# A change to a kernel

A Trainium2 kernel in raw Bass. Each change is traced through the code before it is run; then its result is given, and at the end why.

## The inputs

From the reference program:

~~~python
D_MODEL = 1024
BATCH = 1
SEQ = 512
DEPTH = 1
N_HEADS = 8
HEAD_DIM = 64
ATTN_WIDTH = N_HEADS * HEAD_DIM
MOBA_BLOCK = 256
MOBA_TOPK = 3
Q_CHUNK = 128
POOL_WINDOWS = (2, 4, 8, 16)
N_POOL_GROUPS = len(POOL_WINDOWS)
POOL_WIDTH = D_MODEL // 2
POOL_GROUP_IN = POOL_WIDTH // N_POOL_GROUPS
POOL_GROUP_OUT = D_MODEL // N_POOL_GROUPS
N_BRANCHES = 2
IN_PROJ_WIDTH = 3 * ATTN_WIDTH + POOL_WIDTH + N_BRANCHES * D_MODEL
N_EXPERT_GROUPS = 4
EXPERTS_PER_GROUP = 8
N_EXPERTS = N_EXPERT_GROUPS * EXPERTS_PER_GROUP
TOP_K_INNER = 2
EXPERT_HIDDEN = 256
N_ADA = 6
EPS = 1e-6
kernel_name = "hybrid_moba_pool_hiermoe_adaln"
_drawn_inputs = setup_inputs
def setup_inputs(seed: int = 0) -> dict:
    key = jax.random.key(seed)
    ks = jax.random.split(key, 24)
    f32 = jnp.float32
    L, D = DEPTH, D_MODEL
    def nrm(k, shape, s):
        return jax.random.normal(k, shape, f32) * s
    return {
        "x": nrm(ks[0], (BATCH, SEQ, D), 1.0),
        "c": nrm(ks[1], (BATCH, D), 1.0),
        "w_ada": nrm(ks[2], (L, D, N_ADA * D), 0.5 * D ** -0.5),
        "b_ada": nrm(ks[3], (L, N_ADA * D), 0.01),
        "norm1": 1.0 + nrm(ks[4], (L, D), 0.05),
        "w_in": nrm(ks[5], (L, D, IN_PROJ_WIDTH), D ** -0.5),
        "q_norm": 1.0 + nrm(ks[6], (L, HEAD_DIM), 0.05),
        "k_norm": 1.0 + nrm(ks[7], (L, HEAD_DIM), 0.05),
        "w_attn_up": nrm(ks[8], (L, ATTN_WIDTH, D), ATTN_WIDTH ** -0.5),
        "w_pool": nrm(ks[9], (L, N_POOL_GROUPS, POOL_GROUP_IN, POOL_GROUP_OUT), POOL_GROUP_IN ** -0.5),
        "pool_scale": 1.0 + nrm(ks[10], (L, D), 0.1),
        "w_out": nrm(ks[11], (L, D, D), D ** -0.5),
        "norm2": 1.0 + nrm(ks[12], (L, D), 0.05),
        "w_router_g": nrm(ks[13], (L, D, N_EXPERT_GROUPS), D ** -0.5),
        "b_router_g": nrm(ks[14], (L, N_EXPERT_GROUPS), 0.01),
        "w_router_e": nrm(ks[15], (L, D, N_EXPERTS), D ** -0.5),
        "b_router_e": nrm(ks[16], (L, N_EXPERTS), 0.01),
        "w1": nrm(ks[17], (L, N_EXPERT_GROUPS, EXPERTS_PER_GROUP, D, EXPERT_HIDDEN), D ** -0.5),
        "w3": nrm(ks[18], (L, N_EXPERT_GROUPS, EXPERTS_PER_GROUP, D, EXPERT_HIDDEN), D ** -0.5),
        "w2": nrm(ks[19], (L, N_EXPERT_GROUPS, EXPERTS_PER_GROUP, EXPERT_HIDDEN, D), EXPERT_HIDDEN ** -0.5),
    }
def setup_inputs(seed=0):
    import zlib
    import numpy as np
    out = dict(_drawn_inputs(seed))
    spreads = {}
    factors = {'b_ada': 4.5,
     'norm1': 5.324,
     'q_norm': 8.0,
     'k_norm': 8.0,
     'pool_scale': 3.319,
     'norm2': 3.939,
     'b_router_g': 8.0,
     'b_router_e': 8.0}
    for name, (base, spread) in spreads.items():
        noise = np.random.default_rng([zlib.crc32(name.encode()), seed]).standard_normal(out[name].shape)
        drawn = base * np.exp(spread * noise) if base else spread * noise
        out[name] = __import__('jax').numpy.asarray(drawn.astype(out[name].dtype))
    for name, factor in factors.items():
        out[name] = (out[name] * factor).astype(out[name].dtype)
    return out
~~~

## The kernel

This version passes the check below. Parts that the changes do not touch are left out, as marked.

~~~python
from contextlib import ExitStack
import concourse.bass as bass
from concourse import mybir
F32 = mybir.dt.float32
F32R = mybir.dt.float32r
BF16 = mybir.dt.bfloat16
I32 = mybir.dt.int32
ALU = mybir.AluOpType
ACT = mybir.ActivationFunctionType
AX = mybir.AxisListType
P = 128
T, D = 512, 1024
TT, KT = T // P, D // P
# ... lines 14 to 27 left out
CH = 512
# ... lines 29 to 32 left out
def hybrid_trunk(nc, x, c, w_ada, b_ada, norm1, w_in, q_norm, k_norm, w_attn_up, w_pool, pool_scale, w_out,
# ... lines 34 to 45 left out
    mod_d = nc.dram_tensor("mod_scratch", (2, D), F32).ap()
# ... lines 47 to 49 left out
    with ctx:
# ... lines 51 to 54 left out
        bank = ctx.enter_context(nc.psum_tensor("bank", [P, 8, CH], F32))
# ... lines 56 to 66 left out
        acc = sb("acc", [P, 2, D])
        probs = sb("probs", [P, 2, 2, CH])
        ident = sb("ident", [P, P])
        ones = sb("ones", [P, P])
# ... lines 71 to 77 left out
        cols = sb("cols", [P, 12, KT])
# ... lines 79 to 82 left out
        cth = cols[:, 10, :]
# ... lines 84 to 102 left out
        cH = nc.alloc_sbuf_tensor_at("w_in_chunk_high", [P, KT, CH], F32R, offset=late_at + 4 * 8192)
        cL = nc.alloc_sbuf_tensor_at("w_in_chunk_low", [P, KT, CH], F32R, offset=arena_at + 4 * 14336)
        mH = nc.alloc_sbuf_tensor_at("merged_high", [P, KT, T], F32R, offset=arena_at + 4 * 12288)
        mL = nc.alloc_sbuf_tensor_at("merged_low", [P, KT, T], F32R, offset=late_at + 4 * 8192)
        oL = nc.alloc_sbuf_tensor_at("w_out_low", [P, 2, KT, CH], F32R, offset=late_at)
        oH0 = nc.alloc_sbuf_tensor_at("w_out_high_0", [P, KT, CH], F32R, offset=arena_at + 4 * 8192)
        oH1a = nc.alloc_sbuf_tensor_at("w_out_high_1a", [P, KT // 2, CH], F32R, offset=arena_at + 4 * 6144)
        oH1b = nc.alloc_sbuf_tensor_at("w_out_high_1b", [P, KT // 2, CH], F32R, offset=arena_at + 4 * 16384)
# ... lines 111 to 139 left out
        rows = [acc[:, v, 0:CH] for v in range(2)]
# ... lines 141 to 158 left out
        mod_rows = route[:, 0:CH]
        mod_cols = cols[:, 10:12, :]
        absb = carve(PR, 0, 2, CH)
# ... lines 162 to 175 left out
        sm = ones[:, :]
# ... lines 177 to 179 left out
        RT = acc[:, :, :].rearrange("p a b -> p (a b)")
# ... lines 181 to 188 left out
                return carve(base, used[0] - n, *shape)
            return take
        work = worker(RT, 2 * D)
        lg = work(TT, NG + E)
        geq, goh, gdif, gexp, gpen = (work(TT, NG) for _ in range(5))
        gbest, gscore, gsum, best1, best2, score1, edif = (work(TT) for _ in range(7))
        em, eq1, maskf, rm = (work(TT, E) for _ in range(4))
        maskm, oh2b = (work(TT * E // 2).bitcast(BF16).rearrange("p (t e) -> p t e", t=TT) for _ in range(2))
        tok1, tokg = (work(PAIRS) for _ in range(2))
        work = worker(route[:, :], ROUTE)
        oh1, oh2, rk = (work(TT, E) for _ in range(3))
        cnt = work(E)
        nx = [work(E) for _ in range(3)]
        xsum = st[:, 0:2 * MAXB].rearrange("p (h b) -> p h b", h=2)
        posf = work(2, TT)
        xcmp = carve(g1b[:, :], 768, E // 2, MAXB)
# ... lines 205 to 214 stand in the diff
        IN = [k for k in CHUNKS if k[0] == "in"]
        UNITS = 4 * len(IN)
        U_K, U_V, U_P, U_GP, U_GA = 4, 8, 12, 16, 24
        def slot_of(k):
            return SLOT[at[k]]
        def turn_of(k):
            return SLOT[:at[k] + 1].count(slot_of(k))
        STEPS = HP * TT
        slot_loaded = [sem(f"slot_loaded{i}") for i in range(5)]
        x_loaded = [sem(f"x_loaded{i}") for i in range(TT)]
        c_loaded = sem("c_loaded")
        c_silu = sem("c_silu")
        small_loaded = sem("small_loaded")
        late_loaded = sem("late_loaded")
        cact_ready = sem("cact_ready")
        silu_ready = sem("silu_ready")
# ... lines 231 to 242 left out
        ada_used = sem("ada_used")
# ... lines 244 to 250 left out
        mod_cols_moved = sem("mod_cols_moved")
        mod_stored = sem("mod_stored")
# ... lines 253 to 282 left out
        side_done = sem("side_done")
        side_drained = sem("side_drained")
# ... lines 285 to 357 left out
            eng.wait_ge(xtab_ready, 1)
            return eng.value_load(xtab[0:1, MAXB:MAXB + 1], min_val=0, max_val=MAXB)
        def overflow_blocks(eng, n, body, before=None, after=None):
            with eng.If(n > 0):
                if before:
                    before()
                with eng.Fori(0, n) as b:
                    body(b)
                if after:
                    after()
        def all_experts(step, before_last=None, near_end=None):
            for n in range(E):
                if n == E - RING and before_last:
                    before_last()
                if n == E - 1 and near_end:
                    near_end()
                step(n)
# ... lines 375 to 382 stand in the diff
            return 7 if n < FIRST_A or (n - FIRST_A) % 2 == 0 else 6
        def unit_weights(u):
            w = slot[slot_of(IN[u // 4])].rearrange("p (k n) -> p k n", k=KT)
            return w[:, :, P * (u % 4):P * (u % 4 + 1)]
        def drained(eng, u):
            if u < U_V:
                eng.wait_ge(unit_drained_dve, u + 1)
            else:
                eng.wait_ge(unit_drained_act, u - U_V + 1)
        @block.sync
        def _(sp):
            sp.dma_start(cols[:, C_, :], c.rearrange("b (p k) -> (b p) k", k=KT)).then_inc(c_loaded, 16)
            for n, k in enumerate(CHUNKS):
                if n == 1:
                    for t in range(TT):
                        sp.dma_start(xs[:, t, :], x_v[t]).then_inc(x_loaded[t], 16)
                if n >= 4:
                    before = [m for m in range(n) if SLOT[m] == SLOT[n]]
# ... lines 401 to 413 left out
                    else:
                        sp.wait_ge(ada_used, ADA.index(old) + 1)
                if k == ("out", 1):
                    sp.wait_ge(unit_done, UNITS)
                if k[0] == "ada":
                    src = ada_v[:, 4 * k[2]:4 * k[2] + 4, D * k[1]:D * (k[1] + 1)]
                    dst = slot[SLOT[n]].rearrange("p (k n) -> p k n", k=4)
# ... lines 421 to 423 left out
                elif k[0] == "in":
                    src = win_v[:, :, CH * k[1]:CH * (k[1] + 1)]
                    dst = slot[SLOT[n]].rearrange("p (k n) -> p k n", k=KT)
                elif k[0] == "up":
                    src = wup_v
                    dst = slot[SLOT[n]].rearrange("p (k n) -> p k n", k=HP)
                else:
                    src = wout_v[:, :, CH * k[1]:CH * (k[1] + 1)]
                    dst = slot[SLOT[n]].rearrange("p (k n) -> p k n", k=KT)
                sp.dma_start(dst, src).then_inc(slot_loaded[SLOT[n]], 16)
            sp.wait_ge(side_drained, len(SIDE))
# ... lines 435 to 502 left out
            for n in range(2 * TT):
                t, w = n % TT, slice(CH * (n // TT), CH * (n // TT + 1))
# ... lines 505 to 508 left out
        def _(pe):
            mm = nc.tensor.matmul
# ... lines 511 to 517 left out
            def unit_half(u, h):
# ... lines 519 to 528 left out
                for k in range(4 * h, 4 * h + 4):
# ... lines 530 to 535 left out
                    if u < U_K:
                        last = mm(bank[:, u % 2, :], hT[:, k, m:m + P], w[:, k, :], start=k == 0, stop=k == 7)
                        if u == U_K - 1 and k < KT - 1:
                            last.then_inc(hT_used, 1)
                    elif u < U_P:
                        mm(bank[:, u % 2, :], hH[:, k, m:m + P], cH[:, k, :], start=k == 0, stop=False)
                        mm(bank[:, u % 2, :], hH[:, k, m:m + P], cL[:, k, :], start=False, stop=False)
                        last = mm(bank[:, u % 2, :], hL[:, k, m:m + P], cH[:, k, :], start=False, stop=k == 7)
                        if u == U_V - 1 and k < KT - 1:
                            last.then_inc(cH_used, 1)
                    else:
                        b = u % 2
                        mm(bank[:, b, :], wH[:, b, k, :], hH[:, k, :], start=k == 0, stop=False)
                        mm(bank[:, b, :], wH[:, b, k, :], hL[:, k, :], start=False, stop=False)
                        last = mm(bank[:, b, :], wL[:, b, k, :], hH[:, k, :], start=False, stop=k == 7)
# ... lines 551 to 560 left out
            def scores(a):
# ... lines 562 to 567 left out
                for h in range(2):
                    r = slice(HD * h, HD * (h + 1))
                    mm(bank[:, 2 + h, 0:n], qT[r, j, P * qt:P * (qt + 1)], kT[r, j, 0:n], start=True, stop=True)
                for h in range(2):
                    last = mm(bank[:, 2 + h, P * qt:n], identb[:, :], maskb[:, :], start=False, stop=True,
# ... lines 573 to 584 left out
            def pv(a):
# ... lines 586 to 591 left out
                q = slice(P * (a % 4), P * (a % 4) + P)
                for kt in range(qt + 1):
                    for h in range(2):
                        last = mm(bank[HD * h:HD * (h + 1), 6, q], vt[:, kt, P * j + HD * h:P * j + HD * (h + 1)],
                                  PT[:, a % 2, h, kt, :], start=kt == 0, stop=kt == qt)
                last.then_inc(attn_ready, 1)
            def side(*k):
                n = side_no[k]
                b = side_bank(n)
                if n > FIRST_A + 1:
                    pe.wait_ge(side_drained, n - 1)
                elif n == FIRST_A + 1:
                    pe.wait_ge(attn_drained, STEPS)
                elif n > 0:
                    pe.wait_ge(side_drained, n)
                if k[0] in ("g1", "g2"):
                    pe.wait_ge(ada_used, 2 if k[0] == "g1" else 8)
                    last = mm(bank[:, b, :], ones[:, :], acc[:, k[0] == "g2", CH * k[1]:CH * (k[1] + 1)],
                              start=True, stop=True)
                elif k[0] == "B":
                    m = k[1]
                    pe.wait_ge(pooled, m // 2 + 1)
                    if m == 0:
                        pe.wait_ge(late_loaded, 16 * LATE)
                    last = mm(bank[:, b, :], pw[:, m // 2, P * (m % 2):P * (m % 2) + P], pT[:, m // 2, :],
                              start=True, stop=True)
                elif k[0] == "cols":
                    pe.wait_ge(ada_used, 6)
                    for v in range(2):
                        for h in range(2):
                            r = 64 * v + 32 * h
                            last = mm(bank[r:r + 32, b, :], ones[:, 0:32], acc[:, v, CH * h:CH * (h + 1)],
                                      start=True, stop=True, tile_position=(0, r))
                else:
                    m = k[1]
                    if m == 0:
                        pe.wait_ge(side_drained, n)
                        chunk_here(("up",))
                        pe.wait_ge(attn_drained, STEPS)
                    wu = slot[slot_of(("up",))].rearrange("p (k n) -> p k n", k=HP)
                    for kk in range(HP):
                        last = mm(bank[:, b, :], wu[:, kk, P * m:P * (m + 1)], attnT[:, kk, :],
                                  start=kk == 0, stop=kk == HP - 1)
                last.then_inc(side_done, 1)
            def ada_rows(v, part_half):
                n = 2 * v + part_half
                w = slot[n].rearrange("p (k n) -> p k n", k=4)
                for kk in range(4):
                    if n == 3 and kk == 0:
                        pe.wait_ge(first_half_loaded, 16)
                    elif n < 3 or kk == 2:
                        pe.wait_ge(slot_loaded[n], 16)
                    k = 4 * part_half + kk
                    for h in range(2):
                        r = 64 * h + 32 * (k % 2)
                        last = mm(bank[r:r + 32, 7, :], c32[:, k, :], w[:, kk, CH * h:CH * (h + 1)],
                                  start=k < 2, stop=k >= KT - 2, tile_position=(0, r))
                last.then_inc(ada_rows_done, 1)
            def ada_columns(v):
                pe.wait_ge(ada_rows_out, v + 1)
                for m in range(KT // 2):
                    last = mm(bank[:, 6, 8 * v + m:8 * v + KT:KT // 2], rows[v][:, P * m:P * (m + 1)], halves,
                              start=True, stop=True)
                last.then_inc(ada_cols_done, 1)
            def keep_warm(count, b, first=0, n=CH):
                for _ in range(count):
                    mm(bank[:, b, first:first + n], ident[:, :], g2b[:, 0:n] if n > P else ones[:, 0:n],
# ... lines 659 to 663 left out
            mm(bank[:, 6, 16:48], vecs, ident[0:32, 0:32], start=True, stop=True).then_inc(vecs_ready, 1)
# ... lines 665 to 673 left out
            ada_columns(1)
            for t in range(TT):
                x_transposes([7], t)
            pe.wait_ge(ab1_ready, 2)
            for t in range(TT):
                x_transposes([6], t)
            for u in range(UNITS):
                a = u - U_P
                if 0 <= a < STEPS:
                    scores(a)
                unit_half(u, 0)
                if 0 <= a - 1 < STEPS:
                    prob_transposes(a - 1)
                unit_half(u, 1)
                if 1 <= u <= U_V:
                    qk_transposes(u - 1)
                if 0 <= a - 2 < STEPS:
# ... lines 691 to 702 stand in the diff
                n = t + TT * h
                if n >= 2:
                    pe.wait_ge(yo_drained, n - 1)
                ts = slice(P * t, P * (t + 1))
                for k in range(KT):
                    if t == 0:
                        pe.wait_ge(oL_ready, KT * h + k + 1)
                        if h == 0:
                            pe.wait_ge(mL_ready, k + 1)
                    mm(bank[:, n % 2, :], mH[:, k, ts], w_out_high(h, k), start=k == 0, stop=False)
                    mm(bank[:, n % 2, :], mH[:, k, ts], oL[:, h, k, :], start=False, stop=False)
                    last = mm(bank[:, n % 2, :], mL[:, k, ts], w_out_high(h, k), start=False, stop=k == KT - 1)
                last.then_inc(yo_done, 1)
            def h2_transposes(t):
                pe.wait_ge(xn2_ready, t + 1)
                if t >= 2:
                    pe.wait_ge(h2T_dve, t - 1)
# ... lines 720 to 724 left out
            def router(t):
# ... lines 726 to 728 left out
                for k in range(KT):
                    mm(o, h2T[:, t % 2, k, :], wr[:, k, :], start=k == 0, stop=False)
                mm(o, ones[0:1, :], br[:, :], start=False, stop=True).then_inc(logits_ready, 1)
            pe.wait_ge(side_drained, len(SIDE))
# ... lines 733 to 746 left out
            for t in range(TT):
                for s in range(t):
                    mm(bank[:, 7, 32 * t:32 * (t + 1)], onesb[:, :], maskm[:, s, :], start=s == 0, stop=False)
                mm(bank[:, 7, 32 * t:32 * (t + 1)], lowb[:, :], maskm[:, t, :], start=t == 0, stop=True)
            for s in range(TT):
                last = mm(bank[:, 7, 128:160], onesb[:, :], maskm[:, s, :], start=s == 0, stop=s == TT - 1)
            last.then_inc(rank_ready, 1)
            def slot_sums(g, pairs=None):
                pe.wait_ge(place_ready, g + 1)
                for q in pairs or IDX_GROUPS[g]:
                    for c, rhs in ((0, tokc[:, :, :]), (2, oh2b[:, :, 2 * q:2 * q + 2])):
                        for t in range(TT):
                            e = 2 * (q - IDX_GROUPS[g][0])
                            lhs = place[g][t][:, e:e + 2, :].rearrange("p e s -> p (e s)")
                            last = mm(idx_bank(g)[:, 4 * q + c:4 * q + c + 2], lhs, rhs[:, t, :],
                                      start=t == 0, stop=t == TT - 1)
                    if q >= STORED:
                        i = q - STORED
                        for t in range(TT):
                            e = 2 * (q - IDX_GROUPS[g][0])
                            lhs = place[g][t][:, e:e + 2, :].rearrange("p e s -> p (e s)")
                            last = mm(idx_bank(g)[:, 64 + 6 * i:64 + 6 * i + 6], lhs,
# ... lines 769 to 784 left out
            def gate_up(n):
# ... lines 786 to 792 left out
                for k in range(KT):
                    r = slice(SLOTS * (k % 2), SLOTS * (k % 2 + 1))
                    last = mm(bank[r, 2 + n % 2, :].rearrange("p (w f) -> p w f", w=2),
# ... lines 796 to 800 left out
            def fold_halves(n):
# ... lines 802 to 804 left out
                for w in range(2):
                    for ft in range(FT):
                        last = mm(bank[:, 4 + n % 2, SLOTS * (2 * w + ft):SLOTS * (2 * w + ft + 1)],
                                  absb[:, n % 2, F * w + ft:F * (w + 1):FT], fold[:, :], start=True, stop=True)
                last.then_inc(st_done, 1)
            def down(n):
# ... lines 811 to 817 left out
                for ft in range(FT):
                    for h in range(2):
                        for x, s in enumerate(slots):
                            last = mm(bank[SLOTS * x:SLOTS * (x + 1), 6 + h, :], hid[:, x, ft, :],
                                      w2s[s][:, ft, CH * h:CH * (h + 1)], start=ft == 0, stop=ft == FT - 1)
# ... lines 823 to 831 left out
            def spread(q, n):
                i, t, w = q - STORED, n % TT, slice(CH * (n // TT), CH * (n // TT + 1))
                for part in range(2):
                    last = mm(bank[:, n, :], spreadT[:, i, t, :], yHL[:, i, part, w],
# ... lines 836 to 858 left out
            def overflow(b):
                pe.wait_ge(x_place, b + 1)
                for n in range(2 * TT):
                    mm(bank[0:SLOTS, 0, 0:2], xplace[:, n, :], tokc[:, n % TT, :],
                       start=n == 0, stop=n == 2 * TT - 1)
                for n in range(TT, 2 * TT):
                    last = mm(bank[0:SLOTS, 0, 2:3], xplace[:, n, :], onesb[:, 0:1],
# ... lines 866 to 874 left out
                for k in range(KT):
                    r = slice(SLOTS * (k % 2), SLOTS * (k % 2 + 1))
                    last = mm(bank[r, 2, :].rearrange("p (w f) -> p w f", w=2), xgT[0][:, k, 0:SLOTS],
# ... lines 878 to 880 left out
                for w in range(2):
                    for ft in range(FT):
                        last = mm(bank[:, 4, SLOTS * (2 * w + ft):SLOTS * (2 * w + ft + 1)],
# ... lines 884 to 886 left out
                for ft in range(FT):
                    for h in range(2):
                        last = mm(bank[0:SLOTS, 6 + h, :], hid[:, 0, ft, :],
                                  w2s[0][:, ft, CH * h:CH * (h + 1)], start=ft == 0, stop=ft == FT - 1)
# ... lines 891 to 893 left out
        def _(act):
# ... lines 895 to 897 left out
            act.dma_start(cols[:, N2, :], norm2.rearrange("b (p k) -> (b p) k", k=KT)).then_inc(small_loaded, 16)
            act.dma_start(cols[:, BA:BA + 6, :], bada_v).then_inc(small_loaded, 16)
            for h in range(2):
                r = slice(HD * h, HD * (h + 1))
# ... lines 902 to 904 left out
            sc.activation(cth, cols[:, C_, :], ACT.Tanh, scale=0.5).then_inc(cact_ready, 1)
# ... lines 906 to 916 left out
                if a >= 2:
                    act.wait_ge(PT_ready, a - 1)
                for h in range(2):
                    sc.activation(probs[:, a % 2, h, 0:n], bank[:, 2 + h, 0:n], ACT.Exp,
                                  bias=st[:, 18 + h + 4 * (a % 2):19 + h + 4 * (a % 2)],
                                  accum_out=st[:, 28 + h + 4 * (a % 2):29 + h + 4 * (a % 2)]).then_inc(probs_raw, 1)
            def attend_pt(a):
                n = P * (a % TT + 1)
                act.wait_ge(PT_ready, a + 1)
                if a >= 2:
                    act.wait_ge(attn_ready, a - 1)
                sc.copy(PT[:, a % 2].rearrange("p h k q -> p h (k q)")[:, :, 0:n],
                        bank[:, 4:6, 0:n]).then_inc(PT_drained, 1)
            def attend_out(a):
                act.wait_ge(attn_ready, a + 1)
                sc.copy(attnT[:, a // TT, P * (a % TT):P * (a % TT + 1)],
                        bank[:, 6, P * (a % 4):P * (a % 4 + 1)]).then_inc(attn_drained, 1)
# ... lines 934 to 940 stand in the diff
                sc.copy(wH[:, u % 2], unit_weights(u)).then_inc(wH_ready, 1)
            for u in range(UNITS):
                a = u - U_P
                if U_P <= u + 1 < UNITS:
                    weights_high(u + 1)
                if u in (1, U_V - 1):
                    c_ = 1 if u == 1 else 2
                    act.wait_ge(slot_loaded[slot_of(IN[c_])], 16 * turn_of(IN[c_]))
                    if c_ == 1:
                        act.wait_ge(xT_ready, 12)
                    w = slot[slot_of(IN[c_])].rearrange("p (k n) -> p k n", k=KT)
                    for k in range(KT):
                        if c_ == 2 and k < KT - 1:
                            act.wait_ge(cH_used, k + 1)
                        elif c_ == 2:
                            act.wait_ge(unit_done, U_V)
                        sc.copy(cH[:, k, :], w[:, k, :]).then_inc(cH_ready, 1)
# ... lines 958 to 976 left out
                elif u < U_GP:
                    sc.copy(pT[:, u - U_P, :], bank[:, u % 2, :]).then_inc(unit_drained_act, 1)
                else:
                    m = (u - U_GP) % KT
                    to = m if u >= U_GA else m % 2
                    if U_GP + 2 <= u <= U_GA:
                        act.wait_ge(side_drained, side_no[("B", min(m - 2 if u < U_GA else 7, 7))] + 1)
# ... lines 984 to 992 left out
            def merged_high(m):
                act.wait_ge(side_drained, side_no[("A", m)] + 1)
# ... lines 995 to 999 left out
            act.wait_ge(unit_done, UNITS)
# ... lines 1001 to 1003 left out
            act.wait_ge(side_done, len(SIDE))
            out_weights_high(1, range(4, KT))
            def square(t):
                act.wait_ge(yo_drained, TT + t + 1)
                if t == 0:
                    act.wait_ge(unit_done, UNITS)
# ... lines 1010 to 1053 left out
            def y_high(i, h):
                w = slice(CH * h, CH * (h + 1))
# ... lines 1056 to 1072 left out
                              ACT.Tanh, scale=0.5).then_inc(x_th, 1)
            overflow_blocks(act, counts[0], overflow)
        @block.vector
        def _(dve):
            v = nc.vector
            count = [0]
            def link(ins):
                count[0] += 1
                ins.then_inc(chain, 1)
                dve.wait_ge(chain, count[0])
            def ada(i, steps=range(4)):
                k = ADA[i]
                part, half = k[1], k[2]
                b = {2: 0, 3: 1, 4: 0, 5: 1}[part]
                w = slot[slot_of(k)].rearrange("p (k n) -> p k n", k=4)
                if steps[0] == 0:
                    dve.wait_ge(slot_loaded[slot_of(k)], 16 * turn_of(k))
                    if half == 0 and part == 4:
                        dve.wait_ge(side_done, 2)
                    if half == 0 and part == 5:
                        dve.wait_ge(side_done, side_no[("cols",)] + 1)
                for kk in steps:
                    cc = cols[:, C_, 4 * half + kk:4 * half + kk + 1]
                    if half == 0 and kk == 0:
                        ins = v.tensor_scalar(acc[:, b, :], w[:, kk, :], cc, None, ALU.mult)
                    else:
                        ins = v.scalar_tensor_tensor(out=acc[:, b, :], in0=w[:, kk, :], scalar=cc,
                                                     in1=acc[:, b, :], op0=ALU.mult, op1=ALU.add)
                    if kk < 3:
                        link(ins)
                if steps[-1] == 3:
                    ins.then_inc(ada_used, 1)
                    dve.wait_ge(ada_used, i + 1)
            v.memset(PR[:, 1024:1280], 0.0)
            dve.wait_ge(cact_ready, 1)
            link(v.scalar_tensor_tensor(out=cols[:, C_, :], in0=cth, scalar=1.0, in1=cols[:, C_, :],
                                        op0=ALU.add, op1=ALU.mult))
            link(v.tensor_scalar(c32[:, :, 0], cols[:, C_, :], 0.5, None, ALU.mult))
            ins = v.tensor_scalar(cols[:, C_, :], cols[:, C_, :], 0.5, None, ALU.mult)
            ins.then_inc(c_silu, 1)
            dve.wait_ge(c_silu, 1)
# ... lines 1114 to 1120 left out
            def norm_cols(src, nrow, dst, jb_scale, jb_shift, done):
                link(v.tensor_tensor(dst[:, 1, :], src[:, 8:16], cols[:, BA + jb_shift, :], ALU.add))
                link(v.tensor_tensor(dst[:, 0, :], src[:, 0:8], cols[:, BA + jb_scale, :], ALU.add))
                v.scalar_tensor_tensor(out=dst[:, 0, :], in0=dst[:, 0, :], scalar=1.0, in1=cols[:, nrow, :],
                                       op0=ALU.add, op1=ALU.mult).then_inc(done, 1)
            dve.wait_ge(vecs_ready, 1)
            v.tensor_copy(cols[:, N1, :], bank[:, 6, 16:24])
            link(v.tensor_copy(cols[:, BA:BA + 2, :], bank[:, 6, 24:40].rearrange("p (v k) -> p v k", v=2)))
# ... lines 1129 to 1133 left out
            link(v.tensor_tensor(ab1[:, 0, :], bank[:, 6, 0:8], cols[:, BA + 1, :], ALU.add))
            v.scalar_tensor_tensor(out=ab1[:, 0, :], in0=ab1[:, 0, :], scalar=1.0, in1=cols[:, N1, :],
                                   op0=ALU.add, op1=ALU.mult).then_inc(ab1_ready, 1)
            row_parts(1)
            v.tensor_tensor(ab1[:, 1, :], bank[:, 6, 8:16], cols[:, BA, :], ALU.add).then_inc(ab1_ready, 1)
# ... lines 1139 to 1181 left out
                v.tensor_scalar(st[:, 18 + o:20 + o], st[:, 16 + o:18 + o], -1.0, None,
                                ALU.mult).then_inc(negmax_ready, 1)
            def attend_norm(a):
                n = P * (a % TT + 1)
                o = 4 * (a % 2)
                dve.wait_ge(probs_raw, 2 * a + 2)
                link(v.reciprocal(st[:, 30 + o:32 + o], st[:, 28 + o:30 + o]))
                for h in range(2):
                    last = v.tensor_scalar(probs[:, a % 2, h, 0:n], probs[:, a % 2, h, 0:n],
                                           st[:, 30 + o + h:31 + o + h], None, ALU.mult)
                last.then_inc(probs_ready, 1)
            def side(*k):
                n = side_no[k]
                b = side_bank(n)
                dve.wait_ge(side_done, n + 1)
                if k[0] in ("g1", "g2"):
                    g = (g1b if k[0] == "g1" else g2b)[:, CH * k[1]:CH * (k[1] + 1)]
                    dve.wait_ge(g_bias_loaded, 32)
                    v.tensor_tensor(g, bank[:, b, :], g, ALU.add).then_inc(side_drained, 1)
                elif k[0] == "cols":
                    v.tensor_copy(mod_rows, bank[:, b, :]).then_inc(side_drained, 1)
                elif k[0] == "B":
                    m = k[1]
                    if m == 0:
                        dve.wait_ge(xT_ready, 12)
                        dve.wait_ge(late_loaded, 16 * LATE)
                        link(v.tensor_scalar(cols[:, PS, :], cols[:, PS, :], 0.5, None, ALU.mult))
                    dve.wait_ge(unit_drained_act, U_GP - U_V + m + 1)
                    link(v.tensor_scalar(mergedT[:, m, :], bank[:, b, :], cols[:, PS, m:m + 1], None, ALU.mult))
                    v.scalar_tensor_tensor(out=mergedT[:, m, :], in0=sg[:, m % 2, :], scalar=1.0,
                                           in1=mergedT[:, m, :], op0=ALU.add, op1=ALU.mult).then_inc(side_drained, 1)
                else:
                    m = k[1]
                    dve.wait_ge(unit_drained_act, U_GA - U_V + m + 1)
                    link(v.scalar_tensor_tensor(out=sg[:, m, :], in0=sg[:, m, :], scalar=1.0, in1=bank[:, b, :],
                                                op0=ALU.add, op1=ALU.mult))
# ... lines 1218 to 1225 stand in the diff
                    for k in range(KT):
                        if k < KT - 1:
                            dve.wait_ge(hT_used, k + 1)
                        else:
                            dve.wait_ge(unit_done, U_K)
                        dve.wait_ge(hH_ready, k + 1)
                        v.tensor_tensor(hL[:, k, :], hT[:, k, :], hH[:, k, :].bitcast(F32),
                                        ALU.subtract).then_inc(hL_ready, 1)
                if u == U_V - 1:
                    chunk_low(2, range(KT))
                if 0 <= a < STEPS:
                    attend_max(a)
                if 1 <= u <= 8:
                    qk_gain(u - 1)
                if u < U_V:
                    qk_norm(u)
                    if u in ADA_STEPS:
                        ada(*ADA_STEPS[u])
                    qk_scale(u)
                if u in (0, 1):
# ... lines 1246 to 1260 stand in the diff
                    attend_norm(a)
                for steps in ADA_AT.get(u, ()):
                    ada(*steps)
            def out_weights_low(h, ks):
                w = slot[slot_of(("out", h))].rearrange("p (k n) -> p k n", k=KT)
                for k in ks:
                    dve.wait_ge(oH_ready, KT * h + k + 1)
                    v.tensor_tensor(oL[:, h, k, :], w[:, k, :], w_out_high(h, k).bitcast(F32),
                                    ALU.subtract).then_inc(oL_ready, 1)
            def merged_low(m):
                dve.wait_ge(mH_ready, m + 1)
                v.tensor_tensor(mL[:, m, :], mergedT[:, m, :], mH[:, m, :].bitcast(F32),
                                ALU.subtract).then_inc(mL_ready, 1)
            lows = {0: [(0, range(0, 4))], 1: [(0, range(4, 8))], 2: [0, 1], 3: [(1, range(0, 4))], 4: [2, 3],
                    5: [4], 6: [5], 7: [6, 7, (1, range(4, 8))]}
            for m in range(KT):
                side("A", m)
# ... lines 1278 to 1282 left out
            def residual(t, h):
                n = t + TT * h
                dve.wait_ge(yo_done, n + 1)
                w = slice(CH * h, CH * (h + 1))
                tmp = acc[:, n % 2, w]
# ... lines 1288 to 1350 left out
            def one_hot(g, ts):
                qs = IDX_GROUPS[g]
                es, n = slice(2 * qs[0], 2 * qs[-1] + 2), 2 * len(qs)
# ... lines 1354 to 1358 left out
            def indices(g):
# ... lines 1360 to 1367 left out
                for x in range(2):
                    r = slice(SLOTS * x, SLOTS * (x + 1))
# ... lines 1370 to 1372 left out
            def weights_of_last():
                es, S = slice(2 * STORED, E), [P, TT, 2 * LAST]
# ... lines 1375 to 1381 left out
            def weights_by_slot():
                for i in range(LAST):
                    for x in range(2):
                        r = slice(SLOTS * x, SLOTS * (x + 1))
# ... lines 1386 to 1413 left out
            def drain_y(q):
# ... lines 1415 to 1417 left out
                for h in range(2):
                    w = slice(CH * h, CH * (h + 1))
                    last = v.tensor_tensor(ysb[q % 3][:, w], bank[:, 6 + h, :], g2b[:, w], ALU.mult)
                last.then_inc(y_drained, 1)
            def drain_last(i):
# ... lines 1423 to 1425 left out
                for h in range(2):
                    w = slice(CH * h, CH * (h + 1))
# ... lines 1428 to 1433 left out
            def y_low(i, h):
                w = slice(CH * h, CH * (h + 1))
# ... lines 1436 to 1525 left out
            for n in range(2 * TT):
                t, w = n % TT, slice(CH * (n // TT), CH * (n // TT + 1))
                dve.wait_ge(spread_done, n + 1)
                v.tensor_tensor(xs[:, t, w], bank[:, n, :], xs[:, t, w], ALU.add).then_inc(out_ready, 1)
            def overflow(b):
# ... lines 1531 to 1538 left out
                r = slice(0, SLOTS)
# ... lines 1540 to 1569 left out
                for h in range(2):
                    w = slice(CH * h, CH * (h + 1))
# ... lines 1572 to 1584 left out
        def _(pool):
# ... lines 1586 to 1600 left out
            g.memset(ones[:, :], 1.0)
# ... lines 1602 to 1619 left out
            g.iota(iota_e, pattern=[[-1, E]], base=E, **kw)
            g.iota(iota_b, pattern=[[1, MAXB]], base=0, **kw)
            g.iota(iota_s, pattern=[[1, SLOTS]], base=1, **kw).then_inc(iotas_ready, 1)
            link(g.memset(nhalf[:, :], -0.5))
            g.memset(gidxx[:, :], 2 * OUT_OF_BOUNDS)
            g.memset(sidxx[:, :], 2 * OUT_OF_BOUNDS).then_inc(consts_ready, 1)
            pool.wait_ge(x_var, 1)
            g.tensor_tensor(st[:, 12:16], st[:, 4:8], nhalf[:, 0:4], ALU.pow).then_inc(x_rstd, 1)
            pool.wait_ge(slot_loaded[0], 32)
            pool.dma_start(cols[:, PS, :], pool_scale.rearrange("b (m p) -> (b p) m", p=P),
                           allow_slow_non_contiguous=True).then_inc(late_loaded, 16)
            pool.dma_start(wr[:, :, 0:NG], w_router_g.rearrange("l (p k) n -> (l p) k n", k=KT)).then_inc(late_loaded, 16)
            pool.dma_start(wr[:, :, NG:NG + E], w_router_e.rearrange("l (p k) n -> (l p) k n", k=KT)).then_inc(late_loaded, 16)
            pool.dma_start(br[:, 0:NG], b_router_g).then_inc(late_loaded, 16)
            pool.dma_start(br[:, NG:NG + E], b_router_e).then_inc(late_loaded, 16)
            for u in range(U_V):
                pool.wait_ge(qk_var, u + 1)
# ... lines 1637 to 1647 stand in the diff
                src, s, b = pT[:, gi, :], 1, 0
                while s < w:
                    dst = ptmp[b]
                    g.tensor_copy(dst[:, 0:s], src[:, 0:s])
                    link(g.tensor_tensor(dst[:, s:T], src[:, s:T], src[:, 0:T - s], ALU.add))
                    src, s, b = dst, 2 * s, 1 - b
                g.tensor_tensor(src[:, 0:w - 1], src[:, 0:w - 1], recip[:, 0:w - 1], ALU.mult)
# ... lines 1655 to 1660 stand in the diff
                           route[:, 0:CH].unsqueeze(1).broadcast_to([P, 4 * T // P, CH])).then_inc(y_zeroed, 16)
            for t in range(TT):
                pool.wait_ge(x1_var, t + 1)
                g.tensor_tensor(st[:, 44 + t:45 + t], st[:, 40 + t:41 + t], nhalf[:, 0:1],
                                ALU.pow).then_inc(x1_rstd, 1)
            def gather(dst, ix, done):
                pool.indirect_dma_start(out=dst, out_offset=None, in_=xn2_d,
                                        in_offset=bass.IndirectOffsetOnAxis(ap=ix, axis=0),
                                        bounds_check=T - 1, oob_is_err=False).then_inc(done, 16)
            def scatter(src, ix, done, table=y_d):
                pool.indirect_dma_start(out=table, out_offset=bass.IndirectOffsetOnAxis(ap=ix, axis=0), in_=src,
                                        in_offset=None, bounds_check=2 * T - 1, oob_is_err=False).then_inc(done, 16)
            pool.wait_ge(xn2_stored, 16 * TT)
            for q in range(STORED + 5):
                if q >= 5:
                    if q == 5:
                        pool.wait_ge(sidx_ready, len(IDX_GROUPS))
# ... lines 1678 to 1722 left out
~~~

## The check

Each version is built for the chip and then run in the instruction-level simulator with its race detector on. The run must end, and the outputs must be finite and agree with the reference within bounds. A version can fail by a data race, a semaphore race, a deadlock, NaN or inf, wrong values, a read of memory that it has not written, or a refusal by the build. The simulator fills memory that was never written with NaN and refuses most reads of bytes that still belong to an earlier tile.

## Change 1, to the kernel above

~~~diff
--- before.py
+++ after.py
@@ -205,10 +205,10 @@
         xem = wr[:, :, :].rearrange("p k n -> p (k n)")[:, 0:TT * E].rearrange("p (t e) -> p t e", t=TT)
         ysb = [carve(PR, 1024, D), carve(RT, 0, D), carve(RT, D, D)]
         CHUNKS = [("ada", 1, 0), ("ada", 1, 1), ("ada", 0, 0), ("ada", 0, 1), ("in", 0), ("in", 1), ("ada", 2, 0),
-                  ("ada", 2, 1), ("ada", 3, 0), ("ada", 3, 1), ("in", 2), ("ada", 4, 0), ("ada", 4, 1),
-                  ("ada", 5, 0), ("ada", 5, 1), ("in", 3), ("in", 6), ("in", 7), ("in", 4), ("in", 5), ("up",),
+                  ("ada", 2, 1), ("ada", 3, 0), ("ada", 3, 1), ("in", 2), ("in", 3), ("ada", 4, 0), ("in", 6),
+                  ("ada", 4, 1), ("in", 7), ("ada", 5, 0), ("in", 4), ("ada", 5, 1), ("in", 5), ("up",),
                   ("out", 0), ("out", 1)]
-        SLOT = [0, 1, 2, 3, 0, 1, 2, 4, 2, 4, 0, 2, 4, 2, 4, 1, 0, 1, 0, 1, 0, 1, 2]
+        SLOT = [0, 1, 2, 3, 0, 1, 2, 4, 2, 4, 0, 1, 0, 0, 1, 1, 0, 0, 1, 1, 0, 1, 2]
         at = {k: n for n, k in enumerate(CHUNKS)}
         ADA_NOW = CHUNKS[:4]
         ADA = [k for k in CHUNKS[4:] if k[0] == "ada"]
@@ -375,8 +375,8 @@
         ROWS_AT = {1: 1, 2: 2, **{n: (n + 3) // 2 for n in range(3, E - 4, 2)}}
         xplace = MG.bitcast(BF16)[:, 0:2 * TT * SLOTS].rearrange("p (n s) -> p n s", s=SLOTS)
         block = ctx.enter_context(nc.Block())
-        SIDE = ([("g1", 0), ("g1", 1), ("cols",), ("g2", 0), ("g2", 1)] + [("B", m) for m in range(KT)]
-                + [("A", m) for m in range(KT)])
+        SIDE = ([("g1", 0), ("g1", 1)] + [("B", m) for m in range(3)] + [("cols",)]
+                + [("B", m) for m in range(3, KT)] + [("g2", 0), ("g2", 1)] + [("A", m) for m in range(KT)])
         side_no = {k: n for n, k in enumerate(SIDE)}
         FIRST_A = side_no[("A", 0)]
         def side_bank(n):
@@ -691,12 +691,12 @@
                     pv(a - 2)
                 if u in (4, 6):
                     side("g1", u // 2 - 2)
-                if u == 9:
-                    side("cols")
-                if u in (12, 14):
-                    side("g2", u // 2 - 6)
                 if U_GP + 1 <= u <= U_GA:
                     side("B", u - 1 - U_GP)
+                if u == U_GP + 3:
+                    side("cols")
+                if u in (27, 29):
+                    side("g2", (u - 27) // 2)
             for m in range(KT):
                 side("A", m)
             def project(t, h):
@@ -934,7 +934,7 @@
             def weights_high(u):
                 k = IN[u // 4]
                 if u < U_P + 2:
-                    act.wait_ge(ada_used, 7)
+                    act.wait_ge(ada_used, 4)
                 else:
                     act.wait_ge(unit_done, u - 1)
                 act.wait_ge(slot_loaded[slot_of(k)], 16 * turn_of(k))
@@ -1218,8 +1218,9 @@
                     v.scalar_tensor_tensor(out=mergedT[:, m, :], in0=sg[:, m, :], scalar=0.5, in1=mergedT[:, m, :],
                                            op0=ALU.mult, op1=ALU.add).then_inc(side_drained, 1)
             early, later = range(0, 2), range(2, 4)
-            ADA_STEPS = {1: (0, early), 2: (1, early), 3: (2, early), 4: (2, later), 5: (3, early), 6: (3, later), 7: (4, early)}
-            ADA_AT = {1: [(0, later)], 2: [(1, later)], 8: [(4, later), (5,)], 10: [(6,)], 11: [(7,)]}
+            ADA_STEPS = {1: (0, early), 2: (1, early), 3: (2, early), 4: (2, later), 5: (3, early), 6: (3, later)}
+            ADA_AT = {1: [(0, later)], 2: [(1, later)], 9: [(4, early)], 10: [(4, later)], 16: [(5, early)],
+                      17: [(5, later)], 20: [(6, early)], 21: [(6, later)], 24: [(7, early)], 25: [(7, later)]}
             for u in range(UNITS):
                 a = u - U_P
                 if u == U_K - 1:
@@ -1246,15 +1247,15 @@
                     chunk_low(1, range(4 * u, 4 * u + 4))
                 if u in (5, 7):
                     side("g1", u // 2 - 2)
-                if u == 10:
-                    side("cols")
-                if u in (13, 15):
-                    side("g2", u // 2 - 6)
-                if u == 16:
+                if u == 24:
                     dve.wait_ge(mod_cols_moved, 16)
                     norm_cols(mod_cols.rearrange("p v k -> p (v k)"), N2, ab2, 4, 3, ab2_ready)
                 if U_GP + 2 <= u <= U_GA + 1:
                     side("B", u - 2 - U_GP)
+                if u == U_GP + 4:
+                    side("cols")
+                if u in (28, 30):
+                    side("g2", (u - 28) // 2)
                 if U_P <= u + 1 < UNITS:
                     weights_low(u + 1)
                 if 0 <= a < STEPS:
@@ -1637,11 +1638,7 @@
                 if u >= 2:
                     pool.wait_ge(unit_drained_dve, u - 1)
                 g.tensor_tensor(ss[:, u % 2, 1, :], ss[:, u % 2, 0, :], nhalf[:, :], ALU.pow).then_inc(qk_rstd, 1)
-            pool.wait_ge(side_drained, side_no[("cols",)] + 1)
-            pool.dma_start(mod_d.rearrange("v (h n) -> (v h) n", h=2), mod_rows[0:P:32, :]).then_inc(mod_stored, 16)
-            pool.wait_ge(mod_stored, 16)
-            pool.dma_start(mod_cols, mod_d.rearrange("v (p k) -> p v k", k=KT)).then_inc(mod_cols_moved, 16)
-            pool.wait_ge(ada_used, len(ADA))
+            pool.wait_ge(ada_used, 4)
             pool.dma_start(pw, w_pool.rearrange("l g c n -> (l c) g n")).then_inc(late_loaded, 16)
             for gi, w in enumerate(WINDOWS):
                 pool.wait_ge(unit_drained_act, U_P - U_V + gi + 1)
@@ -1655,6 +1652,10 @@
                 link(g.tensor_scalar(src[:, w - 1:T], src[:, w - 1:T], 1.0 / w, None, ALU.mult))
                 g.tensor_tensor(pT[:, gi, :], src, pT[:, gi, :], ALU.subtract).then_inc(pooled, 1)
                 pool.wait_ge(pooled, gi + 1)
+            pool.wait_ge(side_drained, side_no[("cols",)] + 1)
+            pool.dma_start(mod_d.rearrange("v (h n) -> (v h) n", h=2), mod_rows[0:P:32, :]).then_inc(mod_stored, 16)
+            pool.wait_ge(mod_stored, 16)
+            pool.dma_start(mod_cols, mod_d.rearrange("v (p k) -> p v k", k=KT)).then_inc(mod_cols_moved, 16)
             pool.wait_ge(mod_cols_moved, 16)
             link(g.memset(route[:, 0:CH], 0.0))
             pool.dma_start(y_d.rearrange("(p n) (h d) -> p (n h) d", p=P, h=2),
~~~

### Trace

**Step 1. The hunks.**
- `CHUNKS`/`SLOT`: new load order. "in3" is now chunk 11 in slot 1, and the part 4 and 5 ada chunks alternate with in6, in7, in4, in5 in slots 0 and 1.
- `SIDE`: g1,0; g1,1; B0; B1; B2; cols; B3..B7; g2,0; g2,1; A0..A7. This touches semaphores `side_done` and `side_drained`, and bank 7.
- PE: cols at u == 19, g2 at 27 and 29, and B as before at 17..24.
- ACT `weights_high`: `ada_used` 4 instead of 7, guarding `wH`.
- DVE tables: `ada` steps at 9, 10, 16, 17, 20, 21, 24, 25.
- DVE sides: cols at 20, g2 at 28 and 30, `norm_cols` for `ab2` at 24.
- Pool: the wait before `pw` becomes 4, and the `mod_d` round trip moves after the pooling loop.

**Step 2. Slots.** The two lists pair as: 4 in0/0, 5 in1/1, 6 ada2,0/2, 7 ada2,1/4, 8 ada3,0/2, 9 ada3,1/4, 10 in2/0, 11 in3/1, 12 ada4,0/0, 13 in6/0, 14 ada4,1/1, 15 in7/1, 16 ada5,0/0, 17 in4/0, 18 ada5,1/1, 19 in5/1, 20 up/0, 21 out0/1, 22 out1/2. That is 23 entries each. `IN` keeps the order in0, in1, in2, in3, in6, in7, in4, in5, so `U_K`..`U_GA` stay valid. `turn_of` counts from the same lists, so its values follow.

**Step 3. Can the loads arrive in time?** ada4,0 follows in2 in slot 0. DVE needs it at u=9. The in2 chunk is copied to `cH` (ACT, u=7) and `cL` (`chunk_low(2, ...)`, DVE, u=7), and PE then reads only `cH`, `cL`. A reload after those copies would be in time. The exact SP wait is in lines 401 to 413, which are left out. In6 (needed by `weights_high(16)`, ACT u=15) follows `ada` index 4, finished at DVE u=10. ada4,1 follows in3, whose last DVE reader is `weights_low(15)` at u=14, and it is needed at u=16. In7 needs `ada` index 5, done at u=17, and is wanted for unit 20. ada5,0 follows `weights_low(19)` at u=18 and is wanted at u=20. In4 follows u=21 and is wanted for unit 24. ada5,1 follows `weights_low(23)` at u=22 and is wanted at u=24. The schedule is feasible as far as the printed lines go.

**Step 4. Is `acc` overwritten too soon?** Part 4 writes `acc[:, 0]` after `dve.wait_ge(side_done, 2)`, that is after both g1 matmuls. Part 5 writes `acc[:, 1]` at u=20 after `side_no[("cols",)] + 1` = 6. The cols matmul waits for `ada_used` 6, met at DVE u=17. g2 waits for 8, met at u=25, before PE u=27. Those guards still name the right events, provided the cols matmul itself is reached.

**Step 5. `wH` and `pw`.** With ada chunks out of slots 2 and 4 after index 3, `ada_used` 4 covers the last ada reader of either slot. Where `wH` and `pw` lie is in omitted lines, so no more can be concluded about them.

**Step 6. Side handshake around cols: can PE pass it?** In PE `side`, `n = side_no[k]`, and `FIRST_A` = 13. For n from 1 to 13 the branch is `pe.wait_ge(side_drained, n)`. First trips: g1,0 at PE u=4 is drained at DVE u=5, and g1,1 at u=6 is drained at u=7, giving `side_drained` = 2. B0 (n=2) is issued at u=17 and needs 2. B1 (n=3) at u=18 needs 3, supplied by B0's drain in DVE u=18. B2 (n=4) at u=19 needs 4, supplied by B1's drain in DVE u=19.

Immediately after B2, still in PE iteration 19, `if u == U_GP + 3: side("cols")` runs with n=5 and waits for `side_drained` >= 5. The fifth drain is B2's. DVE issues it under `side("B", u - 2 - U_GP)`, which gives m=2 only at u=20.

**Step 7. What stands before B2's drain on DVE?** In DVE iteration 20, a = 8 and `STEPS = HP * TT`. `ATTN_WIDTH` is 512, so HP = 4 head pairs and STEPS = 16. `attend_max(8)` therefore runs, and it is placed before the side block. Its tail sets `st[:, 18 + o...]` and `negmax_ready`, the bias for `ACT.Exp` over `bank[:, 2 + h, 0:n]`. It must take the maximum of scores(8). The wait is in lines 1139 to 1181, left out, but a maximum of scores needs those scores, and a version without the wait would race.

On PE, `scores(a)` with a = 8 is the first work of iteration 20, after all of iteration 19, cols included. The PE stream is issued in order, so a blocked wait at cols keeps scores(8) from being issued. Only LDWEIGHTS may be pulled ahead inside PE, by the Trainium skill's TensorE page, and that does not jump a sequencer wait for later matmuls.

The cycle is: PE cols (u=19) waits for the B2 drain; the B2 drain stands behind DVE `attend_max(8)`; `attend_max(8)` waits for PE scores(8); scores(8) stands behind PE cols.

**Step 8. Could another increment supply the fifth drain?** `side_drained` is incremented only in DVE `side`. By the end of DVE u=19 the calls made are g1,0, g1,1, B0, B1, which is four. The DVE cols call comes after B2 in u=20. None can lift it to 5. Had the wait been met only one iteration later, as with B3 at u=20 (n=6, cols drained in DVE u=20 after `attend_max(8)`), it would hold, which shows that two sides in one PE iteration are the problem.

**Step 9. The other sides.** g2,0 (n=11, PE u=27) needs B7's drain at DVE u=25, and g2,1 (n=12, u=29) needs the drain at u=28. A0 (n=13) needs the u=30 drain. These close. The Pool round trip needs the cols drain and the fourth `pooled` step, and `norm_cols` at DVE u=24 follows both. It is never reached.

**Step 10. Weighing.** The cycle in steps 6 to 8 holds on every schedule, since both streams are in order. Possible trouble in the omitted SP waits would itself most likely be a stall. Aliasing of `wH` or `pw` is unproved. The forecast is that PE stops at cols in iteration 19 with `side_drained` at 4 and the run does not end.

Verdict before the run: it deadlocks (chance of passing: 4 in 100).

### Result

The version deadlocked.

~~~text
DeadlockException: Deadlock detected!
simulate(): machine quiescent with 7 timeline(s) still parked — deadlock:
  Core 0: DVE waits for PE, PE waits for DVE.
  The program has branches, so an instruction said to be still to come may never run.
  Core 0: DVE is stuck at I-4244 (TensorReduce, kernel.py:1181): scores_ready (Sem159) is 8 and must be >= 9. PE I-1119 (Matmult, kernel.py:572) would add 1, but comes 8 instructions after I-1110, where PE is stuck; 7 more instructions would add to it.
  Core 0: PE is stuck at I-1110 (EventSemaphore, just before kernel.py:623): side_drained (Sem168) is 4 and must be >= 5. DVE I-4251 (TensorScalarPtr, kernel.py:1211) would add 1, but comes 4 instructions after I-4244, where DVE is stuck; 16 more instructions would add to it.
  Core 0: ACT is stuck at I-3380 (EventSemaphore, just before kernel.py:920): negmax_ready (Sem160) is 8 and must be >= 9. DVE I-4246 (TensorScalarPtr, kernel.py:1182) would add 1, but comes 1 instruction after I-4244, where DVE is stuck; 7 more instructions would add to it.
  Core 0: PL is stuck at I-5372 (DMACopy, kernel.py:1656): side_drained (Sem168) is 4 and must be >= 6. DVE I-4251 (TensorScalarPtr, kernel.py:1211) would add 1, but comes 4 instructions after I-4244, where DVE is stuck; 16 more instructions would add to it.
  Core 0: SP is stuck at I-101 (DMACopy, kernel.py:433): ada_used (Sem127) is 6 and must be >= 7. DVE I-4285 (TensorScalarPtr, kernel.py:1099) would add 1, but comes 24 instructions after I-4244, where DVE is stuck; 1 more instruction would add to it.
~~~

## Trying a fix

Steps 6 to 8 found it: PE I-1110 has side_drained 4 of 5, DVE I-4244 has scores_ready 8 of 9. The repair can issue scores(8) before the cols wait and still keep cols before B3; moving only the PE call does both.

~~~diff
--- before.py
+++ after.py
@@ -692,8 +692,8 @@
                 if u in (4, 6):
                     side("g1", u // 2 - 2)
+                if u == U_GP + 4:
+                    side("cols")
                 if U_GP + 1 <= u <= U_GA:
                     side("B", u - 1 - U_GP)
-                if u == U_GP + 3:
-                    side("cols")
                 if u in (27, 29):
                     side("g2", (u - 27) // 2)
~~~

In iteration 20, PE issues scores(8) first. DVE can then pass attend_max(8), drain B2 for cols (n=5), and drain cols for B3 (n=6). The increments and the SIDE order stay unchanged, and the ada step at 20 still follows cols. The remaining risk is a race the deadlock hid: mod_rows, wH or pw may share memory with something whose carving is left out, and the loads may meet omitted SP waits. Chance of passing: 77 in 100.

The patched version passed the check.

The pass confirms that issuing `cols` one PE iteration later, after `scores(8)` and before B3, cures the stall in the simulator; the patched version was not run on a chip. It gives up only the place of `cols` in PE iteration 19 and keeps the rest of the change. Draining B2 at the end of DVE iteration 19 looks like another place for the repair; no run tried that. The run reported no race over `mod_rows`, `wH` or `pw`.

## Why change 1 failed

The code rule that decides is `elif n > 0: pe.wait_ge(side_drained, n)`: a side up to A0 (n = 13) may start only after every earlier side has been drained. A drain that stands behind work of the next PE iteration therefore cannot release a second side in the present one. The kernel before the change issued `cols` alone in PE iteration 9 and drained it in DVE iteration 10, before the B sides and the scores.

A chip would hang too: the Trainium skill's page "Debugging Trainium Hangs" names an unsatisfiable set of semaphore waits as a cause of hangs. Not run there.

The trace in hindsight. Steps 6 to 8 decided it. Step 7 inferred the wait inside `attend_max` from left-out lines, and the message confirms it. Step 8 also pointed to the way out, with B3 in iteration 20, whose wait is met after `attend_max(8)`. Its conclusion that two sides in one PE iteration are the problem is too broad: the patched version issues `cols` and B3 both in PE iteration 20 and passes, because scores(8) is issued before them and the drain of `cols` stands behind no later PE work. Step 3 rested on left-out SP waits, and step 5 left the placement of `wH` and `pw` open. The failing run stopped before the later loads and settled neither; the patched version ran to its end without a stall or a reported race, so both held in that simulated run.

To carry over. When a step is moved into a series where each PE step waits for every earlier drain, check whether the awaited drain stands behind anything that needs PE work issued after the wait. Two steps in one PE iteration are a place to look: the first one's drain may sit in the consumer's next iteration, behind work that needs PE's next iteration.
